# Transformer block with top-64 indexed attention, gated convolution and product-key experts

A Trainium2 kernel in Tile, and a series of changes to it. Each change is traced through the code, then its result is given.

Most weights arrive as [128, 1024] tiles by DMA from the sync queue into `raw` slots, three in `raws` and, during the first phase, three more in `raws1`; `split` turns each into a rounded `hi` (ScalarE copy) and a remainder `lo` (VectorE subtraction), and `mm3` uses three matmuls per product. A first-in, first-out `queue` mixes weight tiles with conditioning rows, which `ada_row` (`first_row` for the first row of an `acc`) sums into `gate1`, `gate2` and `acc`. A loop over 29 `jobs` projects the input while the generators `indexer`, `norms`, `conv_out` and `attend` are advanced a step at a time, so the place of each `yield` fixes the order in which their instructions are issued. Eight `out_proj` trips then combine convolution and attention, and the last phase retrieves 16 experts per head, builds gate matrices from one-hot products in `g_tile`, and accumulates the expert output in PSUM. Dependencies between tile accesses follow code order, so a read is served only by writes issued ahead of it.

## The inputs

The reference program's inputs, by name, type and shape:

~~~text
x: float32 [1, 256, 1024]
c: float32 [1, 1024]
norm1_w: float32 [1024]
norm2_w: float32 [1024]
w_ada: float32 [1024, 6144]
b_ada: float32 [6144]
w_in: float32 [1024, 3656]
q_norm_w: float32 [64]
k_norm_w: float32 [64]
conv_w: float32 [3, 512]
conv_b: float32 [512]
attn_out_norm_w: float32 [512]
conv_out_norm_w: float32 [512]
w_out: float32 [1024, 1024]
peer_wq: float32 [1024, 2048]
peer_subkeys: float32 [8, 2, 128, 128]
peer_u: float32 [16384, 1024]
peer_v: float32 [16384, 1024]
~~~

## The kernel

This version passes the check below.

~~~python
from contextlib import ExitStack
import numpy as np
import concourse.bass as bass
import concourse.tile as tile
from concourse import mybir
F32 = mybir.dt.float32
F32R = mybir.dt.float32r
I32 = mybir.dt.int32
U32 = mybir.dt.uint32
AF = mybir.ActivationFunctionType
OP = mybir.AluOpType
AX = mybir.AxisListType
PSUM = bass.MemoryType.PSUM
D = 1024
L = 256
KD = D // 128
NT = L // 128
H = 8
HD = 64
EPS = 1e-6
NEG = -3.4028234663852886e38
HID = -1.0e30
IDX_TOPK = 64
IDX_SCALE = (64 ** -0.5) * (8 ** -0.5)
ATT_SCALE = HD ** -0.5
NJ = 128
PAIRS = [16 // (a + 1) for a in range(16)]
NC2 = sum(PAIRS)
GT = 4
AHEAD = 2
BUDGET = 1.4
J0 = 64
ADA_AFTER = {n: 1 for n in (1, 2, 3, 4, 6, 8, 10, 12, 14, 17, 18, 20, 21, 22, 24, 25, 26, 28,
                            29, 30, 31, 32, 33, 34)}
def layout(a):
    o = {}
    o["x"] = a["x"][0]
    o["ct"] = a["c"][0].reshape(KD, 128).T
    w_ada = a["w_ada"].reshape(KD, 128, 6, D)
    o["w_ada"] = w_ada.transpose(2, 0, 1, 3)
    b_ada = a["b_ada"].reshape(6, D)
    o["b_gate"] = b_ada[[2, 5]]
    cols = [b_ada[1], b_ada[0], a["norm1_w"], b_ada[4], b_ada[3], a["norm2_w"]]
    o["cols"] = np.stack(cols).reshape(6, KD, 128).transpose(2, 0, 1)
    w = a["w_in"].reshape(KD, 128, -1)
    q, k, v, cb, cc, cx, iq = (w[:, :, i * 512:(i + 1) * 512] for i in range(7))
    ik = w[:, :, 3584:3648]
    iw = w[:, :, 3648:3656]
    def stat(z):
        n = z.shape[2] // 128
        return z.reshape(KD, 128, n, 128).transpose(2, 1, 0, 3)
    o["w_iq"] = stat(iq)
    o["w_ik"] = stat(np.concatenate([ik] + [iw] * 8, axis=2))
    o["w_q"] = stat(q)
    o["w_c"] = np.stack([stat(cc), stat(cx), stat(cb)], axis=1)
    kv = np.stack([k, v])
    o["w_kv"] = kv.reshape(2, 2, 4, 128, 2, 256).transpose(0, 4, 1, 3, 2, 5)
    o["aow"] = a["attn_out_norm_w"].reshape(1, 512)
    o["qk_w"] = np.stack([np.tile(a["q_norm_w"], 2), np.tile(a["k_norm_w"], 2)], axis=1)
    o["conv"] = np.stack([a["conv_w"][0], a["conv_w"][1], a["conv_w"][2], a["conv_b"],
                          a["conv_out_norm_w"]]).reshape(5, 4, 128).transpose(2, 1, 0)
    o["w_out"] = a["w_out"].reshape(KD, 128, D)
    o["wq"] = stat(a["peer_wq"].reshape(KD, 128, 2048))
    o["sk"] = a["peer_subkeys"].reshape(16, 128, 128).transpose(2, 0, 1)
    o["pu"] = a["peer_u"].reshape(128, 128, KD, 128).transpose(1, 3, 2, 0)
    o["pv"] = a["peer_v"].reshape(128, 128, D).transpose(1, 0, 2)
    return {n: np.ascontiguousarray(z) for n, z in o.items()}
def flat(ap):
    return ap.rearrange("p a b -> p (a b)")
def body(tc, i, out, dbg=None):
    nc = tc.nc
    ctx = ExitStack()
    def pool(name, bufs=1, **kw):
        return ctx.enter_context(tc.tile_pool(name=name, bufs=bufs, **kw))
    def dump(name, ap):
        if dbg is not None and name in dbg:
            nc.sync.dma_start(out=dbg[name], in_=ap)
    keep = pool("keep")
    raws = pool("raws", 3)
    his = pool("his", 3)
    los = pool("los", 3)
    p_acc = pool("p_acc", 4, space=PSUM)
    p_mm = pool("p_mm", 2, space=PSUM)
    p_g = pool("p_g", 2, space=PSUM)
    raw_pools = [raws]
    turn = [0]
    def load(src):
        turn[0] += 1
        raw = raw_pools[turn[0] % len(raw_pools)].tile([128, D], F32, name="raw")
        nc.sync.dma_start(out=raw, in_=src)
        return raw
    def split(hi, lo, src):
        nc.scalar.copy(hi, src)
        nc.vector.tensor_tensor(lo, src, hi.bitcast(F32), op=OP.subtract)
    def mm3(ps, a, b, first, last):
        nc.tensor.matmul(ps, a[0], b[0], start=first, stop=False)
        nc.tensor.matmul(ps, a[0], b[1], start=False, stop=False)
        nc.tensor.matmul(ps, a[1], b[0], start=False, stop=last)
    queue = []
    loaded = []
    ahead = []
    def pump(depth):
        while queue and len(loaded) < depth:
            src, use = queue.pop(0)
            loaded.append((load(src), use))
    def advance():
        pump(1)
        raw, use = loaded.pop(0)
        if use is not None:
            use(raw)
            return
        hi = his.tile([128, D], F32R, name="hi")
        lo = los.tile([128, D], F32R, name="lo")
        split(hi, lo, raw)
        ahead.append((hi, lo))
    def fill(n=AHEAD, depth=1):
        while (queue or loaded) and len(ahead) < n:
            pump(depth)
            advance()
        pump(depth)
    def take():
        fill(1)
        return ahead.pop(0)
    ct = keep.tile([128, KD], F32, name="ct")
    nc.sync.dma_start(out=ct, in_=i["ct"])
    ones = keep.tile([128, 128], F32, name="ones")
    nc.vector.memset(ones, 1.0)
    iota = keep.tile([128, 128], F32, name="iota")
    nc.gpsimd.iota(iota, pattern=[[1, 128]], base=0, channel_multiplier=0,
                   allow_small_or_imprecise_dtypes=True)
    ident = keep.tile([128, 128], F32, name="ident")
    nc.gpsimd.affine_select(out=ident, in_=ones, pattern=[[-1, 128]], compare_op=OP.is_equal,
                            fill=0.0, base=0, channel_multiplier=1)
    eps = keep.tile([128, 1], F32, name="eps")
    nc.vector.memset(eps, EPS)
    sc = keep.tile([128, KD], F32, name="sc")
    xs = keep.tile([128, NT, D], F32, name="xs")
    gate2 = keep.tile([128, D], F32, name="gate2")
    h2h = keep.tile([128, KD, L], F32R, name="h2h")
    h2l = keep.tile([128, KD, L], F32R, name="h2l")
    p1 = ExitStack()
    p1.enter_context(tc.manual_schedule())
    def pool1(name, bufs=1, **kw):
        return p1.enter_context(tc.tile_pool(name=name, bufs=bufs, **kw))
    raws1 = pool1("raws1", 3)
    a1 = pool1("a1")
    wk = pool1("wk", 2)
    w1 = pool1("w1")
    raw_pools.append(raws1)
    def rstd(dst, ssq, n):
        nc.scalar.activation(out=dst, in_=ssq, func=AF.Sqrt, scale=1.0 / n, bias=eps)
        nc.vector.reciprocal(dst, dst)
    first = [(m, k) for m in (1, 0) for k in range(KD)]
    held = {}
    def ada_load():
        if first:
            mk = first.pop(0)
            held[mk] = load(i["w_ada"][mk])
    ada_load()
    nc.scalar.activation(out=sc, in_=ct, func=AF.Silu)
    for tb in range(NT):
        nc.sync.dma_start(out=xs[:, tb], in_=i["x"][tb * 128:(tb + 1) * 128])
    for _ in range(4):
        ada_load()
    cols = a1.tile([128, 6, KD], F32, name="cols")
    nc.gpsimd.dma_start(out=cols, in_=i["cols"])
    gate1 = a1.tile([128, D], F32, name="gate1")
    nc.gpsimd.memset(gate1, 0.0)
    nc.gpsimd.dma_start(out=gate1[0:1], in_=i["b_gate"][0:1])
    nc.gpsimd.memset(gate2, 0.0)
    nc.gpsimd.dma_start(out=gate2[0:1], in_=i["b_gate"][1:2])
    qkw2 = a1.tile([128, 2], F32, name="qkw2")
    nc.gpsimd.dma_start(out=qkw2, in_=i["qk_w"])
    cw = a1.tile([128, 4, 5], F32, name="cw")
    nc.gpsimd.dma_start(out=cw, in_=i["conv"])
    aow = a1.tile([128, 512], F32, name="aow")
    nc.gpsimd.dma_start(out=aow, in_=i["aow"].broadcast_to([128, 512]))
    def ada_row(acc, k):
        def use(raw):
            nc.vector.scalar_tensor_tensor(acc, raw, sc[:, k:k + 1], acc, op0=OP.mult, op1=OP.add)
        return use
    def fold(col, acc, each=None):
        ps = p_g.tile([128, KD], F32, name="pg")
        for n in range(KD):
            nc.tensor.matmul(ps[:, n:n + 1], acc[:, n * 128:n * 128 + 128], ones[:, 0:1], start=True, stop=True)
        return lambda: nc.vector.tensor_tensor(col, ps, col, op=OP.add)
    def first_row(acc, k):
        def use(raw):
            nc.vector.tensor_scalar(acc, raw, sc[:, k:k + 1], None, op0=OP.mult)
        return use
    acc = [w1.tile([128, D], F32, name=f"acc{m}") for m in range(2)]
    def ada_use(acc, k):
        return (ada_row if k else first_row)(acc, k)
    def ada_scale(m):
        nc.vector.scalar_tensor_tensor(cols[:, m], cols[:, m], 1.0, cols[:, m + 2], op0=OP.add, op1=OP.mult)
    hb = [w1.tile([128, D], F32, name=f"hb{tb}") for tb in range(NT)]
    xr = a1.tile([128, NT], F32, name="xr")
    ss2 = a1.tile([128, NT, 2], F32, name="ss2")
    h1 = [a1.tile([128, KD, L], F32R, name=n) for n in ("h1h", "h1l")]
    e0 = ExitStack()
    hT = e0.enter_context(tc.tile_pool(name="a0", bufs=1)).tile([128, KD, L], F32, name="hT")
    def normed(tb):
        nc.vector.tensor_tensor(xr[:, tb:tb + 1], ss2[:, tb, 0:1], ss2[:, tb, 1:2], op=OP.add)
        rstd(xr[:, tb:tb + 1], xr[:, tb:tb + 1], D)
        for g in range(2):
            s = slice(g * 512, (g + 1) * 512)
            nc.vector.tensor_scalar(hb[tb][:, s], xs[:, tb, s], xr[:, tb:tb + 1], None, op0=OP.mult)
    def sumsq(tb, g):
        s = slice(g * 512, (g + 1) * 512)
        nc.scalar.activation(out=hb[tb][:, s], in_=xs[:, tb, s], func=AF.Square, accum_out=ss2[:, tb, g:g + 1])
    def transposed(tb):
        for g in range(2):
            pt = p_mm.tile([128, 4, 128], F32, name="mm")
            for k in range(4):
                c = (g * 4 + k) * 128
                nc.tensor.transpose(pt[:, k], hb[tb][:, c:c + 128], ident)
            nc.scalar.copy(hT[:, g * 4:g * 4 + 4, tb * 128:tb * 128 + 128], pt)
    folds = []
    for n, (m, k) in enumerate([(m, k) for m in (1, 0) for k in range(KD)]):
        ada_use(acc[m], k)(held.pop((m, k)))
        ada_load()
        if k == KD - 1:
            folds.append(fold(cols[:, 1 - m], acc[m]))
        if n == 2:
            for tb in range(NT):
                for g in range(2):
                    sumsq(tb, g)
            for tb in range(NT):
                normed(tb)
        if n in (5, 6):
            transposed(n - 5)
    W = [(i["w_ik"][0].rearrange("p k c -> p (k c)"), None)]
    W += [(i["w_iq"][n].rearrange("p k c -> p (k c)"), None) for n in range(4)]
    W += [(i["w_kv"][0, u, kh].rearrange("p k c -> p (k c)"), None) for u in range(2) for kh in range(2)]
    W += [(i["w_q"][n].rearrange("p k c -> p (k c)"), None) for n in range(4)]
    W += [(i["w_c"][n, z].rearrange("p k c -> p (k c)"), None) for n in range(4) for z in range(3)]
    W += [(i["w_kv"][1, u, kh].rearrange("p k c -> p (k c)"), None) for u in range(2) for kh in range(2)]
    W += [(i["w_out"][(n + 4) % KD], None) for n in range(KD)]
    W += [(i["wq"][hp].rearrange("p k c -> p (k c)"), None) for hp in range(16)]
    W += [(i["pu"][j].rearrange("p k c -> p (k c)"), None) for j in range(NJ)]
    ada = [(i["w_ada"][2, k], ada_row(gate1, k)) for k in range(KD)]
    ada += [(i["w_ada"][m, k], ada_use(acc[m - 3], k)) for m in (4, 3) for k in range(KD)]
    for n, w in enumerate(W):
        queue.append(w)
        for _ in range(ADA_AFTER.get(n, 0)):
            queue.append(ada.pop(0))
    assert not ada
    for j in range(NJ):
        if j >= 16 and j % 8 == 0 and j < 80:
            k = (j - 16) // 8
            queue.append((i["w_ada"][5, k], ada_row(gate2, k)))
        queue.append((i["pv"][j], None))
    fill(2, 6)
    for f in folds:
        f()
    ada_scale(0)
    for k in range(KD):
        v = hT[:, k]
        if k % 2 == 0:
            nc.vector.tensor_scalar(v, v, cols[:, 0, k:k + 1], cols[:, 1, k:k + 1], op0=OP.mult, op1=OP.add)
        else:
            nc.scalar.activation(out=v, in_=v, func=AF.Identity, scale=cols[:, 0, k:k + 1],
                                 bias=cols[:, 1, k:k + 1])
        split(h1[0][:, k], h1[1][:, k], v)
    dump("h1h", h1[0].bitcast(F32))
    e0.close()
    wa = pool1("wa", 2)
    a2 = pool1("a2")
    iqT = a1.tile([128, 4, L], F32, name="iqT")
    ikT = a1.tile([128, L], F32, name="ikT")
    iwT = a1.tile([128, L], F32, name="iwT")
    iwt = a1.tile([128, NT, 8], F32, name="iwt")
    kn = a1.tile([128, NT, 512], F32, name="kn")
    vt = a1.tile([128, NT, 512], F32, name="vt")
    kT = a1.tile([128, 4, L], F32, name="kT")
    qT = a1.tile([128, 4, L], F32, name="qT")
    ssk = a1.tile([128, NT, H], F32, name="ssk")
    rk = a1.tile([128, NT, H], F32, name="rk")
    rq = a1.tile([128, NT, H], F32, name="rq")
    qkw = a1.tile([128, 1], F32, name="qkw")
    nc.vector.tensor_scalar(qkw, qkw2[:, 0:1], qkw2[:, 1:2], ATT_SCALE, op0=OP.mult, op1=OP.mult)
    blk = a1.tile([128, 2], F32, name="blk")
    nc.vector.memset(blk, 0.0)
    nc.vector.memset(blk[0:64, 0:1], 1.0)
    nc.vector.memset(blk[64:128, 1:2], 1.0)
    ymh = a1.tile([128, KD, L], F32R, name="ymh")
    yml = a1.tile([128, KD, L], F32R, name="yml")
    yc = a1.tile([128, 4, L], F32, name="yc")
    rc = a1.tile([128, L], F32, name="rc")
    SS = [128 * (tb + 1) for tb in range(NT)]
    TS = [slice(tb * 128, tb * 128 + 128) for tb in range(NT)]
    isc = [a1.tile([128, SS[tb]], F32, name=f"isc{tb}") for tb in range(NT)]
    mb = [a1.tile([128, SS[tb]], F32, name=f"mb{tb}") for tb in range(NT)]
    state = {}
    def four(k):
        pp = (p_g, p_mm)[(k // 2) % 2]
        return pp, ("pg", "mm")[(k // 2) % 2]
    def indexer():
        ps = p_mm.tile([128, NT, 8], F32, name="mm")
        for tb in range(NT):
            nc.tensor.matmul(ps[:, tb], iwT[64:72, TS[tb]], ident[64:72, 64:72], start=True, stop=True)
        nc.vector.tensor_scalar(iwt, ps, IDX_SCALE, None, op0=OP.mult)
        yield 1
        prev = []
        for hp in range(5):
            cur = []
            if hp < 4:
                n = 0
                for h in (2 * hp, 2 * hp + 1):
                    for tb in range(NT):
                        p = slice((h % 2) * 64, (h % 2) * 64 + 64)
                        pp, tag = four(n)
                        n += 1
                        sp = pp.tile([128, SS[tb]], F32, name=tag)
                        nc.tensor.matmul(sp, iqT[p, hp, TS[tb]], ikT[p, :SS[tb]], start=True, stop=True)
                        cur.append((h, tb, sp))
            nxt = []
            for h, tb, sp in cur:
                rl = wk.tile([128, SS[tb]], F32, name=f"rl{tb}")
                nc.scalar.activation(out=rl, in_=sp, func=AF.Relu)
                nxt.append((h, tb, rl))
            for h, tb, rl in prev:
                if h == 0:
                    nc.vector.tensor_scalar(isc[tb], rl, iwt[:, tb, h:h + 1], None, op0=OP.mult)
                else:
                    nc.vector.scalar_tensor_tensor(isc[tb], rl, iwt[:, tb, h:h + 1], isc[tb],
                                                   op0=OP.mult, op1=OP.add)
            prev = nxt
            yield 1
        for tb in range(NT):
            nc.gpsimd.affine_select(out=isc[tb], in_=isc[tb], pattern=[[-1, SS[tb]]], compare_op=OP.is_ge,
                                    fill=NEG, base=tb * 128, channel_multiplier=1)
        yield 1
        mx = [a1.tile([128, 8], F32, name=f"mx{tb}") for tb in range(NT)]
        work = [a1.tile([128, SS[tb]], F32, name=f"work{tb}") for tb in range(NT)]
        cur = isc
        for r in range(IDX_TOPK // 8):
            for tb in range(NT):
                nc.vector.max(out=mx[tb], in_=cur[tb])
            for tb in range(NT):
                nc.vector.match_replace(out=work[tb], in_to_replace=mx[tb], in_values=cur[tb], imm_value=NEG)
            cur = work
            if r % 3:
                yield 1
        for tb in range(NT):
            nc.vector.tensor_tensor(mb[tb], work[tb], isc[tb], op=OP.is_equal)
        for tb in range(NT):
            nc.vector.tensor_scalar(mb[tb], mb[tb], HID, None, op0=OP.mult)
        state["mask"] = True
        yield 1
    def norms():
        rstd(rk, ssk, HD)
        rstd(rq, state["pq"], HD)
        for tb in range(NT):
            kv = kn[:, tb].rearrange("p (h d) -> p h d", d=64)
            nc.vector.tensor_tensor(kv, kv, rk[:, tb, :, None].to_broadcast([128, H, HD]), op=OP.mult)
        yield 1
        for tb in range(NT):
            pt = p_mm.tile([128, 4, 128], F32, name="mm")
            for n in range(4):
                nc.tensor.transpose(pt[:, n], kn[:, tb, n * 128:n * 128 + 128], ident)
            nc.scalar.activation(out=kT[:, :, TS[tb]], in_=pt, func=AF.Copy, scale=qkw)
        yield 1
    mxs = a1.tile([128, NT, H], F32, name="mxs")
    rs = a1.tile([128, NT, H], F32, name="rs")
    ssa = a1.tile([128, NT], F32, name="ssa")
    ra = a1.tile([128, NT], F32, name="ra")
    nm = a1.tile([128, NT, H], F32, name="nm")
    yas = []
    def attend(tb):
        S, t = SS[tb], TS[tb]
        ml = a2.tile([128, H, S], F32, name=f"ml{tb}")
        for g in range(2):
            for n in range(4):
                h = g * 4 + n
                p = slice((h % 2) * 64, (h % 2) * 64 + 64)
                pp, tag = four(n)
                sp = pp.tile([128, S], F32, name=tag)
                nc.tensor.matmul(sp, qT[p, h // 2, t], kT[p, h // 2, :S], start=True, stop=True)
                nc.vector.tensor_tensor_reduce(out=ml[:, h], in0=sp, in1=mb[tb], scale=1.0, scalar=NEG,
                                               op0=OP.add, op1=OP.max, accum_out=mxs[:, tb, h:h + 1])
            yield 1
        nc.vector.scalar_tensor_tensor(nm[:, tb], mxs[:, tb], -1.0, rq[:, tb], op0=OP.mult, op1=OP.mult)
        for h in range(H):
            nc.scalar.activation(out=ml[:, h], in_=ml[:, h], func=AF.Exp, scale=rq[:, tb, h:h + 1],
                                 bias=nm[:, tb, h:h + 1], accum_out=rs[:, tb, h:h + 1])
            if h % 2:
                yield 1
        nc.vector.reciprocal(rs[:, tb], rs[:, tb])
        pts = []
        for g in range(2):
            for sb in range(tb + 1):
                pt = p_mm.tile([128, 4, 128], F32, name="mm")
                for n in range(4):
                    nc.tensor.transpose(pt[:, n], ml[:, g * 4 + n, sb * 128:sb * 128 + 128], ident)
                sT = wa.tile([128, 4, 128], F32, name=f"sT{tb}{sb}")
                nc.scalar.copy(sT, pt)
                pts.append(sT)
            yield 1
        while "v" not in state:
            yield 1
        po = p_g.tile([128, H, HD], F32, name="pg")
        for h in range(H):
            for sb in range(tb + 1):
                nc.tensor.matmul(po[:, h], pts[(h // 4) * (tb + 1) + sb][:, h % 4],
                                 vt[:, sb, h * 64:h * 64 + 64], start=sb == 0, stop=sb == tb)
        ya = wa.tile([128, H, HD], F32, name="ya")
        nc.vector.tensor_tensor(ya, po, rs[:, tb, :, None].to_broadcast([128, H, HD]), op=OP.mult)
        yield 1
        sq = wk.tile([128, 512], F32, name="sq")
        nc.scalar.activation(out=sq, in_=flat(ya), func=AF.Square, accum_out=ssa[:, tb:tb + 1])
        yas.append(ya)
        yield 1
    def attend_out():
        rstd(ra, ssa, 512)
        for tb in range(NT):
            nc.vector.scalar_tensor_tensor(flat(yas[tb]), flat(yas[tb]), ra[:, tb:tb + 1], aow,
                                           op0=OP.mult, op1=OP.mult)
        yield 1
        for tb in range(NT):
            pt = p_mm.tile([128, 4, 128], F32, name="mm")
            for n in range(4):
                nc.tensor.transpose(pt[:, n], flat(yas[tb])[:, n * 128:n * 128 + 128], ident)
            split(ymh[:, 0:4, TS[tb]], yml[:, 0:4, TS[tb]], pt)
        yield 1
    def conv_out():
        yield 1
        nc.scalar.activation(out=rc, in_=state["pss"], func=AF.Sqrt, scale=1.0 / 512, bias=eps)
        nc.vector.reciprocal(rc, rc)
        yield 1
        for n in range(4):
            y = yc[:, n]
            nc.vector.tensor_tensor(y, y, rc, op=OP.mult)
            nc.scalar.activation(out=ymh[:, 4 + n], in_=y, func=AF.Copy, scale=cw[:, n, 4:5])
            if n % 2:
                yield 1
        for n in range(4):
            nc.vector.scalar_tensor_tensor(yml[:, 4 + n], yc[:, n], cw[:, n, 4:5], ymh[:, 4 + n].bitcast(F32),
                                           op0=OP.mult, op1=OP.subtract)
        yield 1
    def ev_copy(dst):
        def f(ps):
            nc.scalar.copy(dst, ps[0])
        return f
    def ev_ik(ps):
        nc.scalar.copy(ikT[0:64], ps[0][0:64])
        nc.scalar.copy(ikT[64:128], ps[0][0:64])
        nc.scalar.copy(iwT[64:72], ps[0][64:72])
    def ev_k(u):
        def f(ps):
            for tb in range(NT):
                dst = kn[:, tb, u * 256:u * 256 + 256]
                nc.scalar.copy(dst, ps[tb])
                sq = wk.tile([128, 4, 64], F32, name="sq")
                nc.scalar.activation(out=flat(sq), in_=dst, func=AF.Square)
                nc.vector.tensor_reduce(out=ssk[:, tb, u * 4:u * 4 + 4], in_=sq, axis=AX.X, op=OP.add)
        return f
    def ev_v(u):
        def f(ps):
            for tb in range(NT):
                nc.scalar.copy(vt[:, tb, u * 256:u * 256 + 256], ps[tb])
        return f
    def ev_q(n):
        def f(ps):
            nc.scalar.copy(qT[:, n], ps[0])
            sq = wk.tile([128, L], F32, name="sq")
            nc.scalar.activation(out=sq, in_=ps[0], func=AF.Square)
            if n == 0:
                state["pq"] = p_acc.tile([128, NT, H], F32, name="acc")
            def stat():
                for tb in range(NT):
                    nc.tensor.matmul(state["pq"][:, tb, 2 * n:2 * n + 2], sq[:, TS[tb]], blk,
                                     start=True, stop=True)
            state["stat"] = stat
        return f
    def ev_cc(n):
        def f(ps):
            state["cc"] = wk.tile([128, L], F32, name="cc")
            nc.scalar.copy(state["cc"], ps[0])
            state["up"] = wk.tile([128, L + 2], F32, name="up")
            nc.gpsimd.memset(state["up"][:, 0:2], 0.0)
        return f
    def ev_cx(n):
        def f(ps):
            up = state["up"]
            nc.vector.tensor_tensor(up[:, 2:], ps[0], state["cc"], op=OP.mult)
            y = yc[:, n]
            nc.vector.tensor_scalar(y, up[:, 0:L], cw[:, n, 0:1], cw[:, n, 3:4], op0=OP.mult, op1=OP.add)
            for j in range(1, 3):
                nc.vector.scalar_tensor_tensor(y, up[:, j:j + L], cw[:, n, j:j + 1], y, op0=OP.mult, op1=OP.add)
        return f
    def ev_cb(n):
        def f(ps):
            y = yc[:, n]
            nc.vector.tensor_tensor(y, ps[0], y, op=OP.mult)
            sq = wk.tile([128, L], F32, name="sq")
            nc.scalar.activation(out=sq, in_=y, func=AF.Square)
            if n == 0:
                state["pss"] = p_acc.tile([128, L], F32, name="acc")
            def stat():
                nc.tensor.matmul(state["pss"], ones, sq, start=n == 0, stop=n == 3)
            state["stat"] = stat
        return f
    def mm_T(ps, w, half):
        for k in range(half * 4, half * 4 + 4):
            s = slice(k * 128, k * 128 + 128)
            mm3(ps[0], (w[0][:, s], w[1][:, s]), (h1[0][:, k], h1[1][:, k]), k == 0, k == KD - 1)
    def mm_kv(kh):
        def f(ps, w, half):
            for k4 in range(half * 2, half * 2 + 2):
                k = kh * 4 + k4
                s = slice(k4 * 256, k4 * 256 + 256)
                for tb in range(NT):
                    mm3(ps[tb], (h1[0][:, k, TS[tb]], h1[1][:, k, TS[tb]]), (w[0][:, s], w[1][:, s]),
                        k == 0, k == KD - 1)
        return f
    jobs = [(mm_T, 1, ev_ik)]
    jobs += [(mm_T, 1, ev_copy(iqT[:, n])) for n in range(4)]
    for u in range(2):
        jobs += [(mm_kv(0), 2, None), (mm_kv(1), 0, ev_k(u))]
    jobs += [(mm_T, 1, ev_q(n)) for n in range(4)]
    for n in range(4):
        jobs += [(mm_T, 1, ev_cc(n)), (mm_T, 1, ev_cx(n)), (mm_T, 1, ev_cb(n))]
    for u in range(2):
        jobs += [(mm_kv(0), 2, None), (mm_kv(1), 0, ev_v(u))]
    side = []
    starts = {5: indexer(), 14: norms(), 25: conv_out()}
    pend = None
    ps = None
    mid = None
    late = {}
    def step(tb):
        if tb in late and next(late[tb], 0) == 0:
            late.pop(tb)
    for n, (mm, banks, ev) in enumerate(jobs):
        if n in starts:
            side.append(starts[n])
        if state.pop("mask", False):
            late[0], late[1] = attend(0), attend(1)
        w = take()
        fill(AHEAD, 6)
        if banks:
            ps = [p_acc.tile([128, 256], F32, name="acc") for _ in range(banks)]
        mm(ps, w, 0)
        stat = state.pop("stat", None)
        if stat is not None:
            stat()
        step(0)
        mm(ps, w, 1)
        if pend is not None:
            pend()
        pend = (lambda ev=ev, ps=ps: ev(ps)) if ev is not None else None
        step(1)
        for z in list(side):
            if next(z, 0) == 0:
                side.remove(z)
    pend()
    state["v"] = True
    for z in side:
        for _ in z:
            pass
    def row_done(acc):
        for n in range(2):
            s = slice(n * 512, (n + 1) * 512)
            ps = p_mm.tile([128, 512], F32, name="mm")
            nc.tensor.matmul(ps, ones, acc[:, s], start=True, stop=True)
            nc.scalar.copy(acc[:, s], ps)
    po = [[p_acc.tile([128, 512], F32, name="acc") for _ in range(2)] for _ in range(NT)]
    def out_proj(n, tb, w, ds=(0, 1)):
        k = (n + 4) % KD
        t = TS[tb]
        for d in ds:
            s = slice(d * 512, d * 512 + 512)
            mm3(po[tb][d], (ymh[:, k, t], yml[:, k, t]), (w[0][:, s], w[1][:, s]), n == 0, n == KD - 1)
    ws = {}
    fin = None
    for n in range(KD):
        ws[n] = take()
        fill(min(AHEAD, KD - 1 - n), 6)
        if n < KD - 2:
            for tb in range(NT):
                out_proj(n, tb, ws[n])
                step(tb)
        if n == 0:
            row_done(gate1)
        if not late and fin is None:
            fin = attend_out()
        if fin is not None:
            next(fin, None)
    dump("ymh", ymh.bitcast(F32))
    def after(tb):
        for d in range(2):
            s = slice(d * 512, d * 512 + 512)
            tmp = wa.tile([128, 512], F32, name="tmp", tag="ya")
            nc.vector.tensor_tensor(tmp, po[tb][d], gate1[:, s], op=OP.mult)
            nc.vector.tensor_tensor(xs[:, tb, s], xs[:, tb, s], tmp, op=OP.add)
            sumsq(tb, d)
    for m in (4, 3):
        fold(cols[:, 7 - m], acc[m - 3])()
    ada_scale(3)
    def second(tb):
        vs = []
        pts = []
        for g in range(2):
            pt = (p_mm, p_g)[g].tile([128, 4, 128], F32, name=("mm", "pg")[g])
            for k in range(4):
                c = (g * 4 + k) * 128
                nc.tensor.transpose(pt[:, k], hb[tb][:, c:c + 128], ident)
            pts.append(pt)
        for g in (1, 0):
            v = wa.tile([128, 4, 128], F32, name="v", tag="sT00")
            for z in range(4):
                k = g * 4 + z
                if g:
                    nc.scalar.activation(out=v[:, z], in_=pts[g][:, z], func=AF.Identity,
                                         scale=cols[:, 3, k:k + 1], bias=cols[:, 4, k:k + 1])
                else:
                    nc.vector.tensor_scalar(v[:, z], pts[g][:, z], cols[:, 3, k:k + 1], cols[:, 4, k:k + 1],
                                            op0=OP.mult, op1=OP.add)
            vs.append((g, v))
        yield 1
        for g, v in reversed(vs):
            s = (slice(None), slice(g * 4, g * 4 + 4), TS[tb])
            split(h2h[s], h2l[s], v)
        yield 1
    for tb in range(NT):
        for d in range(2):
            for n in range(KD - 2, KD):
                out_proj(n, tb, ws[n], (d,))
        after(tb)
        if tb == 0:
            normed(tb)
    gens = [second(tb) for tb in range(NT)]
    next(gens[0])
    normed(1)
    next(gens[0])
    next(gens[1])
    next(gens[1])
    dump("x1", xs)
    dump("h2h", h2h.bitcast(F32))
    raw_pools.pop()
    fill(AHEAD)
    p1.close()
    B0 = pool("B0").tile([128, NJ // 2, L], F32, name="B0")
    tr = pool("tr")
    gw = pool("gw", 2)
    Ti = tr.tile([128, L], F32, name="Ti")
    Tj = tr.tile([128, L], F32, name="Tj")
    Tg = tr.tile([128, L], F32, name="Tg")
    p2 = ExitStack()
    r1 = p2.enter_context(tc.tile_pool(name="r1", bufs=1))
    r2 = p2.enter_context(tc.tile_pool(name="r2", bufs=2))
    def retrieve():
        skT = r1.tile([128, 16, 128], F32, name="skT")
        nc.scalar.dma_start(out=skT, in_=i["sk"])
        v16 = [r1.tile([128, 16, 16], F32, name=f"v16{tb}") for tb in range(NT)]
        x16 = [r1.tile([128, 16, 16], U32, name=f"x16{tb}") for tb in range(NT)]
        def top16(items, tag):
            ws = []
            for c, v, x in items:
                nc.vector.max(out=v[:, 0:8], in_=c)
            for c, v, x in items:
                nc.vector.max_index(out=x[:, 0:8], in_max=v[:, 0:8], in_values=c)
            for n, (c, v, x) in enumerate(items):
                w = r2.tile([128, c.shape[-1]], F32, name=f"{tag}{n}")
                nc.vector.match_replace(out=w, in_to_replace=v[:, 0:8], in_values=c, imm_value=NEG)
                ws.append(w)
            for w, (c, v, x) in zip(ws, items):
                nc.vector.max(out=v[:, 8:16], in_=w)
            for w, (c, v, x) in zip(ws, items):
                nc.vector.max_index(out=x[:, 8:16], in_max=v[:, 8:16], in_values=w)
        def stage1(hp, sg):
            top16([(sg[:, tb], v16[tb][:, hp], x16[tb][:, hp]) for tb in range(NT)], "wv")
        def scores(hp, pqT):
            ps = p_acc.tile([128, NT, 128], F32, name="acc")
            for tb in range(NT):
                nc.tensor.matmul(ps[:, tb], pqT[:, tb * 128:tb * 128 + 128], skT[:, hp], start=True, stop=True)
            sg = r2.tile([128, NT, 128], F32, name="sg", bufs=10)
            nc.scalar.copy(sg, ps)
            todo.append((hp, sg))
        todo = []
        prev = None
        for hp in range(16):
            w = take()
            fill()
            ps = p_mm.tile([128, L], F32, name="mm")
            for k in range(KD):
                s = slice(k * 128, k * 128 + 128)
                mm3(ps, (w[0][:, s], w[1][:, s]), (h2h[:, k], h2l[:, k]), k == 0, k == KD - 1)
                if k == 3 and prev is not None:
                    scores(hp - 1, prev)
            prev = r2.tile([128, L], F32, name="pqT")
            nc.scalar.copy(prev, ps)
            if hp > 2 and hp % 3:
                stage1(*todo.pop(0))
        scores(15, prev)
        yield 0
        for z in todo:
            stage1(*z)
            yield 2.0
        TB = range(NT)
        vv = [v16[tb].rearrange("p (h z) k -> p h z k", z=2) for tb in TB]
        xf = [r1.tile([128, 16, 16], F32, name=f"xf{tb}") for tb in TB]
        xv = [z.rearrange("p (h z) k -> p h z k", z=2) for z in xf]
        for tb in TB:
            nc.vector.tensor_copy(xf[tb], x16[tb])
        for tb in TB:
            nc.vector.tensor_scalar(xv[tb][:, :, 0], xv[tb][:, :, 0], 128.0, None, op0=OP.mult)
        yield 1.2
        cv = [r1.tile([128, H, NC2], F32, name=f"cv{tb}") for tb in TB]
        ce = [r1.tile([128, H, NC2], F32, name=f"ce{tb}") for tb in TB]
        o = 0
        a = 0
        while a < 16:
            nb = PAIRS[a]
            na = 1
            while a + na < 16 and PAIRS[a + na] == nb:
                na += 1
            for tb in TB:
                for c, s in ((cv[tb], vv[tb]), (ce[tb], xv[tb])):
                    dst = c[:, :, o:o + na * nb]
                    if nb == 1:
                        in0 = s[:, :, 0, a:a + na]
                        in1 = s[:, :, 1, 0:1].to_broadcast([128, H, na])
                    elif na == 1:
                        in0 = s[:, :, 0, a:a + 1].to_broadcast([128, H, nb])
                        in1 = s[:, :, 1, 0:nb]
                    else:
                        dst = dst.rearrange("p h (a b) -> p h a b", b=nb)
                        in0 = s[:, :, 0, a:a + na, None].to_broadcast([128, H, na, nb])
                        in1 = s[:, :, 1, None, 0:nb].to_broadcast([128, H, na, nb])
                    nc.vector.tensor_tensor(dst, in0, in1, op=OP.add)
            o += na * nb
            a += na
            yield 0.5
        tv = [r1.tile([128, H, 16], F32, name=f"tv{tb}") for tb in TB]
        tx = [r1.tile([128, H, 16], U32, name=f"tx{tb}") for tb in TB]
        for h in range(H):
            top16([(cv[tb][:, h], tv[tb][:, h], tx[tb][:, h]) for tb in TB], "wc")
            yield 1.2
        tf = [r1.tile([128, H, 16], F32, name=f"tf{tb}") for tb in TB]
        gg = [r1.tile([128, H, 16], F32, name=f"gg{tb}") for tb in TB]
        gs = [r1.tile([128, H], F32, name=f"gs{tb}") for tb in TB]
        ef = [r1.tile([128, H, 16], F32, name=f"ef{tb}") for tb in TB]
        for tb in TB:
            nc.vector.tensor_copy(tf[tb], tx[tb])
            nc.vector.tensor_tensor(gg[tb], tv[tb], tv[tb][:, :, 0:1].to_broadcast([128, H, 16]), op=OP.subtract)
            nc.scalar.activation(out=flat(gg[tb]), in_=flat(gg[tb]), func=AF.Exp)
        yield 0.6
        for tb in TB:
            for h in range(H):
                for k in range(16):
                    ju = r2.tile([128, NC2], F32, name="ju")
                    nc.vector.scalar_tensor_tensor(ju, iota[:, :NC2], tf[tb][:, h, k:k + 1], ce[tb][:, h],
                                                   op0=OP.is_equal, op1=OP.mult,
                                                   accum_out=ef[tb][:, h, k:k + 1])
                    if k % 2:
                        yield 0.37
            nc.vector.tensor_reduce(out=gs[tb], in_=gg[tb], axis=AX.X, op=OP.add)
            nc.vector.reciprocal(gs[tb], gs[tb])
            nc.vector.tensor_tensor(gg[tb], gg[tb], gs[tb][:, :, None].to_broadcast([128, H, 16]), op=OP.mult)
            ei = r1.tile([128, 128], I32, name="ei")
            nc.vector.tensor_copy(ei, flat(ef[tb]))
            yield 0.8
            ih = r1.tile([128, 128], I32, name="ih")
            nc.vector.tensor_scalar(ih, ei, 7, None, op0=OP.arith_shift_right)
            nc.vector.tensor_scalar(ei, ei, 127, None, op0=OP.bitwise_and)
            fi = r1.tile([128, 2, 128], F32, name="fi")
            nc.vector.tensor_copy(fi[:, 0], ih)
            nc.vector.tensor_copy(fi[:, 1], ei)
            pt = p_acc.tile([128, 3, 128], F32, name="acc")
            nc.tensor.transpose(pt[:, 0], fi[:, 0], ident)
            nc.tensor.transpose(pt[:, 1], fi[:, 1], ident)
            nc.tensor.transpose(pt[:, 2], flat(gg[tb]), ident)
            t = slice(tb * 128, tb * 128 + 128)
            nc.scalar.copy(Ti[:, t], pt[:, 0])
            nc.scalar.copy(Tj[:, t], pt[:, 1])
            nc.scalar.copy(Tg[:, t], pt[:, 2])
            yield 0.6
    B1 = None
    def Bj(j):
        return B0[:, j] if j < NJ // 2 else B1[:, j - NJ // 2]
    def u_tile(j, done):
        w = take()
        fill()
        ps = p_mm.tile([128, L], F32, name="mm")
        for k in range(KD):
            s = slice(k * 128, k * 128 + 128)
            mm3(ps, (w[0][:, s], w[1][:, s]), (h2h[:, k], h2l[:, k]), k == 0, k == KD - 1)
        b = Bj(j)
        if done < L:
            nc.scalar.activation(out=b[:, done:], in_=ps[:, done:], func=AF.Gelu_apprx_tanh)
        if done > 0:
            ge = gw.tile([128, L], F32, name="ge")
            nc.scalar.activation(out=ge[:, :done], in_=ps[:, :done], func=AF.Gelu_apprx_tanh)
            nc.vector.tensor_tensor(b[:, :done], b[:, :done], ge[:, :done], op=OP.mult)
    def g_tile(g, j):
        ps = p_g.tile([128, GT, 128], F32, name="pg")
        oi = gw.tile([128, GT, 128], F32, name="oi")
        oj = gw.tile([128, GT, 128], F32, name="oj")
        for n in range(GT):
            t = g * GT + n
            nc.gpsimd.tensor_scalar(oi[:, n], iota, Ti[:, t:t + 1], None, op0=OP.is_equal)
            nc.vector.tensor_scalar(oj[:, n], iota, Tj[:, t:t + 1], Tg[:, t:t + 1],
                                    op0=OP.is_equal, op1=OP.mult)
            nc.tensor.matmul(ps[:, n], oi[:, n], oj[:, n], start=True, stop=True)
        t = slice(g * GT, g * GT + GT)
        hb = NJ // 2
        pv = ps.rearrange("p t j -> p j t")
        for B, j0 in ((B0, 0), (B1, hb)):
            m = min(max(j - j0, 0), hb)
            if m:
                nc.vector.tensor_tensor(B[:, :m, t], pv[:, j0:j0 + m], B[:, :m, t], op=OP.mult)
            if m < hb:
                nc.scalar.copy(B[:, m:, t], pv[:, j0 + m:j0 + hb])
    order = ExitStack()
    order.enter_context(tc.manual_schedule(engines={mybir.EngineType.DVE}))
    gen = retrieve()
    next(gen)
    left = 0.0
    for j in range(J0):
        u_tile(j, 0)
        left += BUDGET
        while left > 0:
            left -= next(gen, 99.0)
    for _ in gen:
        pass
    p2.close()
    order.close()
    B1 = pool("B1").tile([128, NJ // 2, L], F32, name="B1")
    for s in range(NJ - J0):
        g = s
        if g < L // GT:
            g_tile(g, J0 + s)
        u_tile(J0 + s, min(GT * (g + 1), L))
    dump("B0", B0)
    dump("B1", B1)
    po = [[p_acc.tile([128, 512], F32, name="acc") for _ in range(2)] for _ in range(NT)]
    for j in range(NJ):
        v = take()
        fill()
        wh = gw.tile([128, L], F32R, name="wh", tag="oi")
        wl = gw.tile([128, L], F32R, name="wl", tag="oj")
        split(wh, wl, Bj(j))
        for tb in range(NT):
            t = slice(tb * 128, tb * 128 + 128)
            for d in range(2):
                s = slice(d * 512, d * 512 + 512)
                mm3(po[tb][d], (wh[:, t], wl[:, t]), (v[0][:, s], v[1][:, s]), j == 0, j == NJ - 1)
        if j == 96:
            row_done(gate2)
    for tb in range(NT):
        for d in range(2):
            s = slice(d * 512, d * 512 + 512)
            tmp = gw.tile([128, 512], F32, name="oj")
            nc.vector.tensor_tensor(tmp, po[tb][d], gate2[:, s], op=OP.mult)
            nc.vector.tensor_tensor(tmp, xs[:, tb, s], tmp, op=OP.add)
            nc.sync.dma_start(out=out[tb * 128:tb * 128 + 128, s], in_=tmp)
    ctx.close()
def kernel(**inputs):
    import concourse.bacc as bacc
    from concourse.bass_utils import run_bass_kernel_spmd
    nc = bacc.Bacc("TRN2", target_bir_lowering=False, num_devices=1)
    arrays, ins = {}, {}
    for name, a in layout({n: np.asarray(z) for n, z in inputs.items()}).items():
        arrays[f"in_{name}_dram"] = a
        ins[name] = nc.dram_tensor(f"in_{name}_dram", a.shape, mybir.dt.from_np(a.dtype),
                                   kind="ExternalInput").ap()
    out = nc.dram_tensor("out_0_dram", (L, D), F32, kind="ExternalOutput").ap()
    with tile.TileContext(nc) as tc:
        body(tc, ins, out)
    r = run_bass_kernel_spmd(nc, [arrays], core_ids=[0])
    return r.results[0]["out_0_dram"].reshape(1, L, D)
~~~

## The check

Each version is built for the chip and then run in the instruction-level simulator with its race detector on. The run must end, and the outputs must be finite and agree with the reference within bounds. A version can fail by a data race (a PSUM bank conflict among them), a semaphore race, a deadlock, NaN or inf, wrong values, a read of memory that it has not written, or a refusal by the build. The simulator fills memory that was never written with NaN and refuses most reads of bytes that still belong to an earlier tile. Tile gives a tile its slot at its first write; tiles of one tag take their slots in the order in which the code first writes them, while other ready work may be reordered; a deadlock over slots is found when the kernel is built.

## Change 1, to the kernel above

~~~diff
--- before.py
+++ after.py
@@ -556,9 +556,6 @@
                 side.remove(z)
     pend()
     state["v"] = True
-    for z in side:
-        for _ in z:
-            pass
     def row_done(acc):
         for n in range(2):
             s = slice(n * 512, (n + 1) * 512)
~~~

The change deletes the loop that, after the last job and `state["v"] = True`, runs every generator still in `side` to its end. Two things are to be checked: whether `indexer` and `norms` have written `mb` and `kT` by the time `attend` reads them, and whether `conv_out` issues all its writes of `ymh` and `yml` before `out_proj` reads them.

`indexer()` enters `side` at job 5 and yields 13 times: one after `iwt`, five in the `hp` loop, one after `affine_select`, five where `r % 3` is nonzero, one after `state["mask"] = True`. At one advance per job the last yield, behind the writes of `mb`, falls in job 17. `norms()` enters at job 14 and writes `kT` on its second advance, in job 15. The `attend` generators are created in job 18, so both tiles are written first.

`conv_out()` enters at job 25, and `jobs` runs from 0 to 28, so it gets four advances. The first reaches the leading `yield 1`; the second writes `rc`; the third and fourth write `ymh[:, 4 + n]` for n of 0, 1 and then 2, 3. The loop that writes `yml[:, 4 + n]` is the fifth advance, which belonged to the deleted lines. In `out_proj` with n of 0, `k = (n + 4) % KD` is 4, and the third matmul of `mm3` takes `yml[:, k, t]` as `a[1]`. That part of `yml` is read unwritten.

Verdict: it reads memory that it has not written, or goes out of bounds.

Result: the version read memory that it had not written, or went out of bounds.

~~~text
RuntimeError: Attempt to read data for sbuf tensor yml_313 (id: 72) accessed memory that's uninitialized
~~~

## Change 2, to the kernel above

~~~diff
--- before.py
+++ after.py
@@ -27,11 +27,15 @@
 PAIRS = [16 // (a + 1) for a in range(16)]
 NC2 = sum(PAIRS)
 GT = 4
+WARM = (20, 12, 10)
 AHEAD = 2
 BUDGET = 1.4
+SPLIT_WAY = {}
+TRUNC = False
+STARTS = (5, 14, 25)
 J0 = 64
-ADA_AFTER = {n: 1 for n in (1, 2, 3, 4, 6, 8, 10, 12, 14, 17, 18, 20, 21, 22, 24, 25, 26, 28,
-                            29, 30, 31, 32, 33, 34)}
+ADA_WAY = "D" * 24
+ADA_AFTER = {n: 1 for n in range(1, 37) if n % 3}
 def layout(a):
     o = {}
     o["x"] = a["x"][0]
@@ -84,18 +88,26 @@
     p_g = pool("p_g", 2, space=PSUM)
     raw_pools = [raws]
     turn = [0]
+    count = [-1]
     def load(src):
         turn[0] += 1
         raw = raw_pools[turn[0] % len(raw_pools)].tile([128, D], F32, name="raw")
         nc.sync.dma_start(out=raw, in_=src)
         return raw
-    def split(hi, lo, src):
-        nc.scalar.copy(hi, src)
-        nc.vector.tensor_tensor(lo, src, hi.bitcast(F32), op=OP.subtract)
+    def split(hi, lo, src, way="AD"):
+        if way[0] == "A":
+            nc.scalar.copy(hi, src)
+        else:
+            (nc.vector if way[0] == "D" else nc.gpsimd).tensor_copy(hi, src)
+        (nc.vector if way[1] == "D" else nc.gpsimd).tensor_tensor(lo, src, hi.bitcast(F32), op=OP.subtract)
     def mm3(ps, a, b, first, last):
         nc.tensor.matmul(ps, a[0], b[0], start=first, stop=False)
         nc.tensor.matmul(ps, a[0], b[1], start=False, stop=False)
         nc.tensor.matmul(ps, a[1], b[0], start=False, stop=last)
+    def warm(n):
+        ps = p_g.tile([128, 128], F32, name="pg")
+        for _ in range(n):
+            nc.tensor.matmul(ps, ones, ones, start=True, stop=True)
     queue = []
     loaded = []
     ahead = []
@@ -111,7 +123,8 @@
             return
         hi = his.tile([128, D], F32R, name="hi")
         lo = los.tile([128, D], F32R, name="lo")
-        split(hi, lo, raw)
+        count[0] += 1
+        split(hi, lo, raw, SPLIT_WAY.get(count[0], "AD"))
         ahead.append((hi, lo))
     def fill(n=AHEAD, depth=1):
         while (queue or loaded) and len(ahead) < n:
@@ -175,22 +188,23 @@
     nc.gpsimd.dma_start(out=cw, in_=i["conv"])
     aow = a1.tile([128, 512], F32, name="aow")
     nc.gpsimd.dma_start(out=aow, in_=i["aow"].broadcast_to([128, 512]))
-    def ada_row(acc, k):
+    def ada_row(acc, k, way="D"):
         def use(raw):
-            nc.vector.scalar_tensor_tensor(acc, raw, sc[:, k:k + 1], acc, op0=OP.mult, op1=OP.add)
+            if way == "D":
+                nc.vector.scalar_tensor_tensor(acc, raw, sc[:, k:k + 1], acc, op0=OP.mult, op1=OP.add)
+                return
+            if way == "A":
+                nc.scalar.activation(out=raw, in_=raw, func=AF.Copy, scale=sc[:, k:k + 1])
+            else:
+                nc.gpsimd.tensor_scalar(raw, raw, sc[:, k:k + 1], None, op0=OP.mult)
+            nc.gpsimd.tensor_tensor(acc, acc, raw, op=OP.add)
         return use
-    def fold(col, acc, each=None):
+    def fold(col, acc):
         ps = p_g.tile([128, KD], F32, name="pg")
         for n in range(KD):
             nc.tensor.matmul(ps[:, n:n + 1], acc[:, n * 128:n * 128 + 128], ones[:, 0:1], start=True, stop=True)
         return lambda: nc.vector.tensor_tensor(col, ps, col, op=OP.add)
-    def first_row(acc, k):
-        def use(raw):
-            nc.vector.tensor_scalar(acc, raw, sc[:, k:k + 1], None, op0=OP.mult)
-        return use
     acc = [w1.tile([128, D], F32, name=f"acc{m}") for m in range(2)]
-    def ada_use(acc, k):
-        return (ada_row if k else first_row)(acc, k)
     def ada_scale(m):
         nc.vector.scalar_tensor_tensor(cols[:, m], cols[:, m], 1.0, cols[:, m + 2], op0=OP.add, op1=OP.mult)
     hb = [w1.tile([128, D], F32, name=f"hb{tb}") for tb in range(NT)]
@@ -217,8 +231,14 @@
             nc.scalar.copy(hT[:, g * 4:g * 4 + 4, tb * 128:tb * 128 + 128], pt)
     folds = []
     for n, (m, k) in enumerate([(m, k) for m in (1, 0) for k in range(KD)]):
-        ada_use(acc[m], k)(held.pop((m, k)))
+        w = held.pop((m, k))
+        if k:
+            ada_row(acc[m], k)(w)
+        else:
+            nc.vector.tensor_scalar(acc[m], w, sc[:, 0:1], None, op0=OP.mult)
         ada_load()
+        if m == 0 and k == 5:
+            warm(WARM[0])
         if k == KD - 1:
             folds.append(fold(cols[:, 1 - m], acc[m]))
         if n == 2:
@@ -238,8 +258,8 @@
     W += [(i["w_out"][(n + 4) % KD], None) for n in range(KD)]
     W += [(i["wq"][hp].rearrange("p k c -> p (k c)"), None) for hp in range(16)]
     W += [(i["pu"][j].rearrange("p k c -> p (k c)"), None) for j in range(NJ)]
-    ada = [(i["w_ada"][2, k], ada_row(gate1, k)) for k in range(KD)]
-    ada += [(i["w_ada"][m, k], ada_use(acc[m - 3], k)) for m in (4, 3) for k in range(KD)]
+    ada = [(m, z, k) for m, z in ((2, gate1), (4, acc[1]), (3, acc[0])) for k in range(KD)]
+    ada = [(i["w_ada"][m, k], ada_row(z, k, w)) for (m, z, k), w in zip(ada, ADA_WAY)]
     for n, w in enumerate(W):
         queue.append(w)
         for _ in range(ADA_AFTER.get(n, 0)):
@@ -253,6 +273,8 @@
     fill(2, 6)
     for f in folds:
         f()
+    for z in acc:
+        nc.gpsimd.memset(z, 0.0)
     ada_scale(0)
     for k in range(KD):
         v = hT[:, k]
@@ -524,7 +546,7 @@
     for u in range(2):
         jobs += [(mm_kv(0), 2, None), (mm_kv(1), 0, ev_v(u))]
     side = []
-    starts = {5: indexer(), 14: norms(), 25: conv_out()}
+    starts = dict(zip(STARTS, (indexer(), norms(), conv_out())))
     pend = None
     ps = None
     mid = None
@@ -632,9 +654,11 @@
             normed(tb)
     gens = [second(tb) for tb in range(NT)]
     next(gens[0])
+    warm(WARM[1])
     normed(1)
     next(gens[0])
     next(gens[1])
+    warm(WARM[2])
     next(gens[1])
     dump("x1", xs)
     dump("h2h", h2h.bitcast(F32))
@@ -773,7 +797,7 @@
             nc.tensor.transpose(pt[:, 1], fi[:, 1], ident)
             nc.tensor.transpose(pt[:, 2], flat(gg[tb]), ident)
             t = slice(tb * 128, tb * 128 + 128)
-            nc.scalar.copy(Ti[:, t], pt[:, 0])
+            nc.scalar.mul(Ti[:, t], pt[:, 0], -1.0)
             nc.scalar.copy(Tj[:, t], pt[:, 1])
             nc.scalar.copy(Tg[:, t], pt[:, 2])
             yield 0.6
~~~

The change adds warm-up matmuls, engine choices for `split` and `ada_row`, a new `ADA_AFTER`, a memset of `acc` in place of `first_row`, and a factor of -1.0 on the copy into `Ti`. Two things are to be checked: whether each `acc` is cleared after `fold` reads it and before `ada_row` adds to it, and whether `Ti` holds the values `g_tile` compares with `iota`.

`fold` issues its eight matmuls on `acc` in the first loop, at `k == KD - 1`. `nc.gpsimd.memset(z, 0.0)` stands after `for f in folds:`, so the clearing follows those reads. `fill(2, 6)` runs ahead of the memset, but it advances only until `ahead` holds two tiles, and the queue opens with `W[0]` and `W[1]`. The `acc` rows are items 8 to 23 of `ada`, the first of them behind `W[13]`. Each `acc` is zero when its eight additions begin.

`fi[:, 0]` holds `ih`, the expert number shifted right by 7, from 0 to 127. After the transpose, `nc.scalar.mul(Ti[:, t], pt[:, 0], -1.0)` puts values from 0 down to -127 into `Ti`. `g_tile` still computes `oi` from `iota`, 0 to 127, and `Ti[:, t:t + 1]` with `op0=OP.is_equal`, so only index 0 matches. For every other index the row of `oi` is all zero. Partitions 1 to 127 of `ps` become zero, their experts are multiplied away, and `out` is finite but wrong.

Verdict: it gives wrong values.

Result: the version gave wrong values.

~~~text
output 0 (1, 256, 1024): relative error 4.896e-01 (under 2e-2 is asked for); farthest at (0, 29, 256): 8.777721405029297 for -63.58614730834961
~~~

## Change 3, to the kernel above

~~~diff
--- before.py
+++ after.py
@@ -300,7 +300,7 @@
         for tb in range(NT):
             nc.tensor.matmul(ps[:, tb], iwT[64:72, TS[tb]], ident[64:72, 64:72], start=True, stop=True)
         nc.vector.tensor_scalar(iwt, ps, IDX_SCALE, None, op0=OP.mult)
-        yield 1
+        yield
         prev = []
         for hp in range(5):
             cur = []
@@ -326,11 +326,11 @@
                     nc.vector.scalar_tensor_tensor(isc[tb], rl, iwt[:, tb, h:h + 1], isc[tb],
                                                    op0=OP.mult, op1=OP.add)
             prev = nxt
-            yield 1
+            yield
         for tb in range(NT):
             nc.gpsimd.affine_select(out=isc[tb], in_=isc[tb], pattern=[[-1, SS[tb]]], compare_op=OP.is_ge,
                                     fill=NEG, base=tb * 128, channel_multiplier=1)
-        yield 1
+        yield
         mx = [a1.tile([128, 8], F32, name=f"mx{tb}") for tb in range(NT)]
         work = [a1.tile([128, SS[tb]], F32, name=f"work{tb}") for tb in range(NT)]
         cur = isc
@@ -341,26 +341,26 @@
                 nc.vector.match_replace(out=work[tb], in_to_replace=mx[tb], in_values=cur[tb], imm_value=NEG)
             cur = work
             if r % 3:
-                yield 1
+                yield
         for tb in range(NT):
             nc.vector.tensor_tensor(mb[tb], work[tb], isc[tb], op=OP.is_equal)
         for tb in range(NT):
             nc.vector.tensor_scalar(mb[tb], mb[tb], HID, None, op0=OP.mult)
         state["mask"] = True
-        yield 1
+        yield
     def norms():
         rstd(rk, ssk, HD)
         rstd(rq, state["pq"], HD)
         for tb in range(NT):
             kv = kn[:, tb].rearrange("p (h d) -> p h d", d=64)
             nc.vector.tensor_tensor(kv, kv, rk[:, tb, :, None].to_broadcast([128, H, HD]), op=OP.mult)
-        yield 1
+        yield
         for tb in range(NT):
             pt = p_mm.tile([128, 4, 128], F32, name="mm")
             for n in range(4):
                 nc.tensor.transpose(pt[:, n], kn[:, tb, n * 128:n * 128 + 128], ident)
             nc.scalar.activation(out=kT[:, :, TS[tb]], in_=pt, func=AF.Copy, scale=qkw)
-        yield 1
+        yield
     mxs = a1.tile([128, NT, H], F32, name="mxs")
     rs = a1.tile([128, NT, H], F32, name="rs")
     ssa = a1.tile([128, NT], F32, name="ssa")
@@ -379,13 +379,13 @@
                 nc.tensor.matmul(sp, qT[p, h // 2, t], kT[p, h // 2, :S], start=True, stop=True)
                 nc.vector.tensor_tensor_reduce(out=ml[:, h], in0=sp, in1=mb[tb], scale=1.0, scalar=NEG,
                                                op0=OP.add, op1=OP.max, accum_out=mxs[:, tb, h:h + 1])
-            yield 1
+            yield
         nc.vector.scalar_tensor_tensor(nm[:, tb], mxs[:, tb], -1.0, rq[:, tb], op0=OP.mult, op1=OP.mult)
         for h in range(H):
             nc.scalar.activation(out=ml[:, h], in_=ml[:, h], func=AF.Exp, scale=rq[:, tb, h:h + 1],
                                  bias=nm[:, tb, h:h + 1], accum_out=rs[:, tb, h:h + 1])
             if h % 2:
-                yield 1
+                yield
         nc.vector.reciprocal(rs[:, tb], rs[:, tb])
         pts = []
         for g in range(2):
@@ -396,9 +396,7 @@
                 sT = wa.tile([128, 4, 128], F32, name=f"sT{tb}{sb}")
                 nc.scalar.copy(sT, pt)
                 pts.append(sT)
-            yield 1
-        while "v" not in state:
-            yield 1
+            yield
         po = p_g.tile([128, H, HD], F32, name="pg")
         for h in range(H):
             for sb in range(tb + 1):
@@ -406,38 +404,38 @@
                                  vt[:, sb, h * 64:h * 64 + 64], start=sb == 0, stop=sb == tb)
         ya = wa.tile([128, H, HD], F32, name="ya")
         nc.vector.tensor_tensor(ya, po, rs[:, tb, :, None].to_broadcast([128, H, HD]), op=OP.mult)
-        yield 1
+        yield
         sq = wk.tile([128, 512], F32, name="sq")
         nc.scalar.activation(out=sq, in_=flat(ya), func=AF.Square, accum_out=ssa[:, tb:tb + 1])
         yas.append(ya)
-        yield 1
+        yield
     def attend_out():
         rstd(ra, ssa, 512)
         for tb in range(NT):
             nc.vector.scalar_tensor_tensor(flat(yas[tb]), flat(yas[tb]), ra[:, tb:tb + 1], aow,
                                            op0=OP.mult, op1=OP.mult)
-        yield 1
+        yield
         for tb in range(NT):
             pt = p_mm.tile([128, 4, 128], F32, name="mm")
             for n in range(4):
                 nc.tensor.transpose(pt[:, n], flat(yas[tb])[:, n * 128:n * 128 + 128], ident)
             split(ymh[:, 0:4, TS[tb]], yml[:, 0:4, TS[tb]], pt)
-        yield 1
+        yield
     def conv_out():
-        yield 1
+        yield
         nc.scalar.activation(out=rc, in_=state["pss"], func=AF.Sqrt, scale=1.0 / 512, bias=eps)
         nc.vector.reciprocal(rc, rc)
-        yield 1
+        yield
         for n in range(4):
             y = yc[:, n]
             nc.vector.tensor_tensor(y, y, rc, op=OP.mult)
             nc.scalar.activation(out=ymh[:, 4 + n], in_=y, func=AF.Copy, scale=cw[:, n, 4:5])
             if n % 2:
-                yield 1
+                yield
         for n in range(4):
             nc.vector.scalar_tensor_tensor(yml[:, 4 + n], yc[:, n], cw[:, n, 4:5], ymh[:, 4 + n].bitcast(F32),
                                            op0=OP.mult, op1=OP.subtract)
-        yield 1
+        yield
     def ev_copy(dst):
         def f(ps):
             nc.scalar.copy(dst, ps[0])
@@ -555,10 +553,6 @@
             if next(z, 0) == 0:
                 side.remove(z)
     pend()
-    state["v"] = True
-    for z in side:
-        for _ in z:
-            pass
     def row_done(acc):
         for n in range(2):
             s = slice(n * 512, (n + 1) * 512)
@@ -618,11 +612,11 @@
                     nc.vector.tensor_scalar(v[:, z], pts[g][:, z], cols[:, 3, k:k + 1], cols[:, 4, k:k + 1],
                                             op0=OP.mult, op1=OP.add)
             vs.append((g, v))
-        yield 1
+        yield
         for g, v in reversed(vs):
             s = (slice(None), slice(g * 4, g * 4 + 4), TS[tb])
             split(h2h[s], h2l[s], v)
-        yield 1
+        yield
     for tb in range(NT):
         for d in range(2):
             for n in range(KD - 2, KD):
~~~

The change turns `yield 1` into a bare `yield` in the first-phase generators, and removes the wait on `state["v"]` in `attend` and the loop that drains `side`. Two things are to be checked: whether `ev_v` has written every part of `vt` that `attend` multiplies before the matmuls into `po`, and whether `conv_out` has written all of its `yml` before `out_proj` reads it.

`state["mask"]` is set on the 13th advance of `indexer`, in job 17, so `attend(0)` starts at `step(0)` of job 18. Its yields are two for the scores, four in the exponential loop and two for `pts`, used up in jobs 18 to 25. With the wait on `"v"` gone, the ninth advance, between the two halves of job 26, issues the matmuls into `po`, which read `vt[:, sb, h * 64:h * 64 + 64]`. `ev_v(0)` belongs to job 26; it becomes `pend` after that job's second half and runs in job 27. `ev_v(1)` runs in the `pend()` after the loop. Nothing of `vt` has been written when job 26 reads it.

`conv_out` enters at job 25 and gets four advances, up to job 28. Its writes of `yml[:, 4 + n]` lie in the fifth, which the removed loop made, and `out_proj` with n of 0 reads `yml[:, 4, t]`. That is a second fault of the same kind. It stands after the jobs loop, so the read of `vt` is met first.

Verdict: it reads memory that it has not written, or goes out of bounds.

Result: the version read memory that it had not written, or went out of bounds.

~~~text
RuntimeError: Attempt to read data for sbuf tensor vt_300 (id: 63) accessed memory that's uninitialized
~~~

## Change 4, to the kernel above

~~~diff
--- before.py
+++ after.py
@@ -27,11 +27,15 @@
 PAIRS = [16 // (a + 1) for a in range(16)]
 NC2 = sum(PAIRS)
 GT = 4
+WARM = (20, 12, 10)
 AHEAD = 2
 BUDGET = 1.4
+SPLIT_WAY = {}
+TRUNC = False
+STARTS = (5, 14, 25)
 J0 = 64
-ADA_AFTER = {n: 1 for n in (1, 2, 3, 4, 6, 8, 10, 12, 14, 17, 18, 20, 21, 22, 24, 25, 26, 28,
-                            29, 30, 31, 32, 33, 34)}
+ADA_WAY = "D" * 24
+ADA_AFTER = {n: 1 for n in range(1, 37) if n % 3}
 def layout(a):
     o = {}
     o["x"] = a["x"][0]
@@ -84,6 +88,7 @@
     p_g = pool("p_g", 2, space=PSUM)
     raw_pools = [raws]
     turn = [0]
+    count = [-1]
     def load(src):
         turn[0] += 1
         raw = raw_pools[turn[0] % len(raw_pools)].tile([128, D], F32, name="raw")
~~~

The change adds several module constants and a `count` list, and respaces `ADA_AFTER`, which sets where the `ada` loads enter `queue`. Two things are to be checked: whether all `ada` items are queued and consumed before `row_done(gate1)` and the later `fold` read `gate1` and `acc`, and whether the `raw` tiles, in their new order, always find slots in `raws` and `raws1`.

`ADA_AFTER` now holds the numbers from 1 to 35 that 3 does not divide: 24 places for 24 `ada` items, so `assert not ada` holds. The `gate1` rows follow `W[1]` to `W[11]`, the `acc[1]` rows `W[13]` to `W[23]`, the `acc[0]` rows `W[25]` to `W[35]`. `advance()` takes entries in queue order. `W[29]`, the first `w_out` tile, is therefore reached with every `gate1` row added, ahead of `row_done(gate1)`. `W[36]`, taken in the last output trip, lies behind all 24 rows, ahead of the later `fold`.

`load` alternates between `raws` and `raws1` by `turn[0]`, with three slots each, so a load finds a free slot once the load six earlier and all before it are released. `pump(6)` loads only while `loaded` has fewer than six entries, and by then the entry six earlier and all before it have been popped and their `use` or `split` issued. Weight tiles and rows count alike here, so their spacing does not matter. The loads ahead of the first `wq` tile number 16 + 37 + 24 = 77 under either spacing, so the tiles outstanding at `raw_pools.pop()` sit in the same pools.

Verdict: it passes the check.

Result: the version passed the check.
